# A change to a kernel

A Trainium2 kernel in Tile. Each change is traced through the code before it is run; then its result is given, and at the end why.

## The inputs

From the reference program:

~~~python
D_MODEL = 1024
BATCH = 1
SEQ = 512
DEPTH = 4
DEC_BATCH = 1
DEC_SEQ = 64
PAST_LEN = 256
CHUNK = 64
N_MIXERS = 3
N_A = (DEPTH + 2) // 3
N_B = (DEPTH + 1) // 3
N_C = DEPTH // 3
NORM_EPS = 1e-6
NEG_INF = -1e30
A_HEADS = 8
A_HEAD_DIM = D_MODEL // A_HEADS
A_WIDTH = A_HEADS * A_HEAD_DIM
A_BAND_CHUNKS = 9
A_REACH = (A_BAND_CHUNKS - 1) * CHUNK
A_REL_CLIP = 128
B_HEADS = 16
B_KV_HEADS = 4
B_HEAD_DIM = D_MODEL // B_HEADS
B_GROUP = B_HEADS // B_KV_HEADS
B_WIDTH = B_HEADS * B_HEAD_DIM
B_KV_WIDTH = B_KV_HEADS * B_HEAD_DIM
B_WINDOW = 128
B_BAND_CHUNKS = B_WINDOW // CHUNK + 1
B_REACH = B_WINDOW
C_HEADS = 16
C_NOPE = 64
C_ROPE = 32
C_QK = C_NOPE + C_ROPE
C_V = 64
C_Q_LORA = 512
C_KV_LORA = 256
C_WIDTH = C_HEADS * C_V
C_QBLOCK = 128
ROPE_THETA = 10000.0
kernel_name = 'hybrid_stream_encoder_step'
~~~

The reference program's inputs, by name, type and shape:

~~~text
x_prompt: float32 [1, 512, 1024]
x_sample: float32 [1, 64, 1024]
cache_a_k: float32 [2, 1, 256, 8, 128]
cache_a_v: float32 [2, 1, 256, 8, 128]
cache_b_k: float32 [1, 1, 128, 4, 64]
cache_b_v: float32 [1, 1, 128, 4, 64]
cache_c_kv: float32 [1, 1, 256, 256]
cache_c_kr: float32 [1, 1, 256, 32]
a_norm: float32 [2, 1024]
a_w_in: float32 [2, 1024, 4096]
a_q_norm: float32 [2, 128]
a_k_norm: float32 [2, 128]
a_rel_bias: float32 [2, 8, 257]
a_w_out: float32 [2, 1024, 1024]
b_norm: float32 [1, 1024]
b_w_in: float32 [1, 1024, 2560]
b_q_norm: float32 [1, 64]
b_k_norm: float32 [1, 64]
b_sinks: float32 [1, 16]
b_w_out: float32 [1, 1024, 1024]
c_norm: float32 [1, 1024]
c_w_in: float32 [1, 1024, 1824]
c_q_a_norm: float32 [1, 512]
c_w_qb: float32 [1, 512, 1536]
c_kv_a_norm: float32 [1, 256]
c_w_kvb: float32 [1, 256, 2048]
c_q_norm: float32 [1, 96]
c_k_norm: float32 [1, 96]
c_w_out: float32 [1, 1024, 1024]
~~~

## The kernel

This version passes the check below. Parts that the changes do not touch are left out, as marked.

~~~python
from contextlib import ExitStack
import numpy as np
import concourse.bass as bass
import concourse.tile as tile
from concourse import mybir
from concourse._compat import with_exitstack
F32 = mybir.dt.float32
F32R = mybir.dt.float32r
BF16 = mybir.dt.bfloat16
I32 = mybir.dt.int32
AF = mybir.ActivationFunctionType
ALU = mybir.AluOpType
AX = mybir.AxisListType.X
PSUM = bass.MemoryType.PSUM
D = 1024
KD = 8
SEQ = 512
DEC = 64
TOK = SEQ + DEC
PAST = 256
EPS = 1e-6
NEG = -1e30
WS = 4
QB = 4
QSB = 3
GP = {0: [2], 1: [3], 2: [4], 4: [5], 7: [6]}
POST = (6, 7)
CT = (7,)
WB = 8
BQ = 2
TT = [(0, 128), (128, 128), (256, 128), (384, 128), (512, 64)]
HALF = TOK // 2
WT = 2 * TOK + DEC
@with_exitstack
def encoder_step(ctx: ExitStack, tc: tile.TileContext, I, O):
    nc = tc.nc
    V, S, G, PE = nc.vector, nc.scalar, nc.gpsimd, nc.tensor
    ld = nc.sync.dma_start
    const = ctx.enter_context(tc.tile_pool(name="const", bufs=1))
    big = ctx.enter_context(tc.tile_pool(name="big", bufs=1))
    ogp = ctx.enter_context(tc.tile_pool(name="ogp", bufs=1))
    wp = ctx.enter_context(tc.tile_pool(name="wp", bufs=WB))
    work = ctx.enter_context(tc.tile_pool(name="work", bufs=2))
    tiny = ctx.enter_context(tc.tile_pool(name="tiny", bufs=6))
    ps = ctx.enter_context(tc.tile_pool(name="ps", bufs=2, space=PSUM))
    def sb(n, tag, bufs=None, dt=F32, pool=work):
        return pool.tile([128, n], dt, tag=tag, name=tag, bufs=bufs)
    def ps_mm():
        return ps.tile([128, 512], F32, tag="mm", name="mm", bufs=3)
    def ps_any(i):
        return ps_mm() if i % 5 < 3 else ps_s()
    def ps_s():
        return ps.tile([128, 512], F32, tag="s", name="s", bufs=2)
    def ps_t():
        return ps.tile([128, 512], F32, tag="t", name="t", bufs=2)
    def ps_o():
        return ps.tile([128, 512], F32, tag="o", name="o", bufs=1)
    def v3(ap, n):
        return ap.rearrange("p (a b) -> p a b", b=n)
    def v4(ap, m, n):
        return ap.rearrange("p (a b c) -> p a b c", b=m, c=n)
    def bc(ap, *shape):
        return ap.to_broadcast(list(shape))
    ident = sb(128, "ident", pool=const)
    flip = sb(128, "flip", pool=const)
    flip2 = sb(128, "flip2", pool=const)
    par = sb(32, "par", pool=const)
    der = sb(32, "der", pool=const)
    mhalf = sb(1, "mhalf", pool=const)
    V.memset(mhalf, -0.5)
    half = [sb(512, f"half{i}", pool=const) for i in range(2)]
    exz = sb(512, "exz", pool=const)
    for z in half:
        G.memset(z[DEC:], 0.0)
    G.memset(exz, 0.0)
    turn = [0]
    def rows_of(tn):
        if tn == 128:
            return sb(512, "qs", QSB)
        turn[0] ^= 1
        return half[turn[0]]
    ones = sb(128, "ones", pool=const)
    V.memset(ones, 1.0)
    rb = sb(TOK, "rb", pool=const)
    rr = sb(5, "rr", pool=const)
    ep = sb(5, "ep", pool=const)
    late = [None]
    weng = [V]
    def load_x(pool, src):
        xs = []
        for k in range(KD):
            xk = sb(TOK, f"x{k}", pool=pool)
            late[0] = ld(xk, src[128 * k : 128 * k + 128, :]).ins
            xs.append(xk)
        return xs
    def rstd(ss, tn, n, inv, t=None):
        r = sb(n, "nv", pool=tiny)[:tn]
        e = EPS if t is None else ep[:tn, t : t + 1]
        for lo, hi, f in inv if isinstance(inv, list) else [(0, n, inv)]:
            V.tensor_scalar(out=r[:, lo:hi], in0=ss[:, lo:hi], scalar1=f, scalar2=e, op0=ALU.mult, op1=ALU.add)
        G.tensor_tensor(out=r, in0=r, in1=bc(mhalf[:tn], tn, n), op=ALU.pow)
        return r
    def split(h, l, src, eng=None):
        S.activation(h, src, AF.Copy)
        (eng or G).tensor_tensor(out=l, in0=src, in1=h.bitcast(F32), op=ALU.subtract)
    def load_w(srcs, n, inner=None):
        w = sb(512, "ws", WS, pool=wp)
        c = 0
        for s in srcs:
            if inner:
                ld(v3(w[:, :n], inner), s)
            else:
                m = s.shape[-1]
                ld(w[:, c : c + m], s)
                c += m
        h = sb(512, "wh", dt=F32R, pool=wp)
        l = sb(512, "wl", dt=F32R, pool=wp)
        split(h[:, :n], l[:, :n], w[:, :n], weng[0])
        return h, l
    def load_chunk(w, cols, kn=KD):
        n = sum(c[1] for c in cols)
        return [load_w([w[128 * k : 128 * k + 128, c0 : c0 + cn] for c0, cn in cols], n) for k in range(kn)]
    def load_packed(w, c0, n):
        step = 512 // n
        pieces = []
        for k in range(0, KD, step):
            src = w[128 * k : 128 * (k + step), c0 : c0 + n].rearrange("(a p) c -> p a c", p=128)
            h, l = load_w([src], 512, n)
            pieces += [(h[:, n * i : n * i + n], l[:, n * i : n * i + n]) for i in range(step)]
        return pieces
    def lo_at(t0, nh):
        return nh if t0 == nh - DEC else nh + DEC + t0
    def mm_tok(xT, nh, t0, tn, pieces, n, p=None, c0=0, w0=0):
        p = p or ps_mm()
        last = len(pieces) - 1
        out = p[:, c0 : c0 + n]
        ws = slice(w0, w0 + n)
        for i, (h, l) in enumerate(pieces):
            if tn == 128:
                xh = xT[:, i, t0 : t0 + tn]
                xl = xT[:, i, nh + DEC + t0 : nh + DEC + t0 + tn]
                PE.matmul(out, xh, h[:, ws], start=(i == 0), stop=False)
                PE.matmul(out, xh, l[:, ws], start=False, stop=False)
                PE.matmul(out, xl, h[:, ws], start=False, stop=(i == last))
            else:
                xs = xT[:, i, nh - DEC : nh + DEC]
                PE.matmul(out, xs, h[:, ws], start=(i == 0), stop=False)
                PE.matmul(out, xs, l[:, ws], start=False, stop=(i == last))
        if tn == 128:
            return out
        lo = sb(512, "hl", 1)[:64, :n]
        S.activation(lo, out[64:128], AF.Copy)
        V.tensor_tensor(out=lo, in0=out[0:64], in1=lo, op=ALU.add)
        return lo
    def tr(out, in_, perm=None):
        PE.transpose(out, in_, perm or ident)
    def pairs_of(tn, n, w, op):
        qs = rows_of(tn) if tn == 128 else sb(512, "qs", QSB)
        pt = v3(ps_t()[:, : n * tn], tn)
        if tn == 128:
            op(v3(qs[:, : n * w], w), slice(0, n))
        else:
            for e in range(2):
                op(v3(qs[64 * e : 64 * e + 64, : n * w // 2], w), slice(e, n, 2))
        return qs, pt, 128 // tn
    def hl_evac(dst_h, dst_l, src):
        S.activation(dst_h, src, AF.Copy)
        V.tensor_tensor(out=dst_l, in0=src, in1=dst_h.bitcast(F32), op=ALU.subtract)
    def new_acc(pool):
        acc = sb(5 * 128, "acc", pool=pool)
        V.memset(acc[:, TOK:], 1.0)
        return acc
    def feed(k, xk, g, xT, pool, eng, acc):
        S.activation(xT[:, k, :TOK], xk, AF.Copy, scale=g[:, k : k + 1])
        V.scalar_tensor_tensor(out=xT[:, k, TOK + DEC :], in0=xk, scalar=g[:, k : k + 1], in1=xT[:, k, :TOK].bitcast(F32),
                               op0=ALU.mult, op1=ALU.subtract)
        S.activation(xT[:, k, TOK : TOK + DEC], xT[:, k, 2 * TOK :].bitcast(F32), AF.Copy)
        if k == 0:
            S.activation(acc[:, :TOK], xk, AF.Square, scale=1.0 / 32)
        else:
            sq = sb(TOK, "xsq", 2, pool=pool)
            S.activation(sq, xk, AF.Square, scale=1.0 / 32)
            eng.tensor_tensor(out=acc[:, :TOK], in0=acc[:, :TOK], in1=sq, op=ALU.add)
    def stats(pool, acc):
        pt = ps_t()
        for t in range(5):
            PE.matmul(pt[:, 2 * t : 2 * t + 2], acc[:, 128 * t : 128 * t + 128], ones[:, 0:2], start=True, stop=True)
        ve = sb(5, "ve", pool=tiny)
        V.tensor_scalar(out=ve, in0=v3(pt[:, :10], 2)[:, :, 0], scalar1=EPS, scalar2=None, op0=ALU.add)
        end = V.tensor_scalar(out=ep, in0=ve, scalar1=EPS, scalar2=None, op0=ALU.mult)
        G.tensor_tensor(out=rr, in0=ve, in1=bc(mhalf, 128, 5), op=ALU.pow)
        return end.ins
    def spread():
        for (a, b, ts) in ((0, SEQ, range(4)), (SEQ, TOK, (4,))):
            dg = sb(512, "ex", 4)
            for i, t in enumerate(ts):
                V.tensor_scalar(out=dg[:, 128 * i : 128 * i + 128], in0=ident, scalar1=rr[:, t : t + 1], scalar2=None, op0=ALU.mult)
            pb = ps_t()[:, : b - a]
            PE.matmul(pb, ones, dg[:, : b - a], start=True, stop=True)
            S.activation(rb[:, a:b], pb, AF.Copy)
    def og_tiles():
        pairs = [v3(sb(2 * TOK, f"o{b}", pool=ogp), TOK) for b in range(KD // 2)]
        return [p[:, m] for p in pairs for m in range(2)], pairs
    def big_xT():
        return v3(big.tile([128, KD * WT], F32R, tag="T", name="T"), WT)
    def gates(xT, w, c0, ogs, done=None):
        st = []
        def half(m, og, hf):
            if not st:
                st.append(load_packed(w, c0, 128 * len(ogs)))
            pieces = st[0]
            cs = slice(hf * HALF, hf * HALF + HALF)
            ls = slice(TOK + DEC + cs.start, TOK + DEC + cs.stop)
            p = ps_mm()[:, :HALF]
            for k, (h, l) in enumerate(pieces):
                wh = h[:, m * 128 : m * 128 + 128]
                wl = l[:, m * 128 : m * 128 + 128]
                PE.matmul(p, wh, xT[:, k, cs], start=(k == 0), stop=False)
                PE.matmul(p, wh, xT[:, k, ls], start=False, stop=False)
                PE.matmul(p, wl, xT[:, k, cs], start=False, stop=(k == KD - 1))
            zt = v3(sb(TOK, "sq", 2), HALF)
            z, th = zt[:, 0, :], zt[:, 1, :]
            V.tensor_tensor(out=z, in0=p, in1=rb[:, cs], op=ALU.mult)
            S.activation(th, z, AF.Tanh, scale=0.5)
            g = th if done else og[:, cs]
            V.scalar_tensor_tensor(out=g, in0=th, scalar=1.0, in1=z, op0=ALU.add, op1=ALU.mult)
            if done:
# ... lines 228 to 231 left out
    def run(units):
        for u in units:
            u()
    def mix(main, fill):
        n, f = len(main), 0
        for i, u in enumerate(main):
            u()
            while f < len(fill) * (i + 1) // n:
                fill[f]()
                f += 1
    def split_o(oT, b, src):
        S.activation(oT[:, b, :TOK], src, AF.Copy)
        (V if b % 2 == 0 else G).tensor_tensor(out=oT[:, b, TOK:], in0=src, in1=oT[:, b, :TOK].bitcast(F32), op=ALU.subtract)
# ... lines 245 to 261 left out
    def o_evac(dst, o_ps, has_gate=False):
        if has_gate:
            V.scalar_tensor_tensor(out=dst, in0=o_ps, scalar=0.5, in1=dst, op0=ALU.mult, op1=ALU.mult)
        else:
            S.activation(dst, o_ps, AF.Copy, scale=0.5)
    def layer_a(li, xT, first=None):
        w = I["a_w_in"][li]
        with tc.tile_pool(name=f"la{li}", bufs=1, reuse_waits="tile") as lp:
# ... lines 270 to 274 left out
                def unit(t, t0, tn):
                    if not st:
                        st.append(load_chunk(w, [(2048 + 512 * pp, 512)]))
                    if pp not in vs:
                        vs[pp] = v3(sb(5 * 512, "v", 2, pool=lp), 512)
                        G.memset(vs[pp][DEC:, 4, :], 0.0)
                    vt = vs[pp]
                    p = mm_tok(xT, TOK, t0, tn, st[0], 512, ps_any(t) if pieces else None)
                    S.activation(vt[:tn, t, :], p, AF.Copy, scale=rr[:tn, t : t + 1])
                    ld(O["av"][li, t0 : t0 + tn, 512 * pp : 512 * pp + 512], vt[:tn, t, :])
# ... lines 285 to 299 left out
                    def put(out, js):
                        V.tensor_tensor(out=out, in0=v3(p, 128)[:, js], in1=bc(r[:, js].unsqueeze(2), tn, out.shape[1], 128), op=ALU.mult)
# ... lines 302 to 319 left out
            def softmax_tail(e, tot, rows):
                ri = sb(1, "ri", pool=tiny)[:rows]
                V.reciprocal(ri, tot)
                V.tensor_scalar(out=e, in0=e, scalar1=ri, scalar2=None, op0=ALU.mult)
            R = I["a_rel"]
            def attn_units(pr):
# ... lines 326 to 328 left out
                def soft(s, bias, n, ex=None):
                    nm = sb(1, "nm", pool=tiny)
                    tot = sb(1, "tot", pool=tiny)
                    if ex is None:
                        ex = sb(512, "ex", 4)[:, :n]
                    V.tensor_tensor_reduce(out=ex, in0=s, in1=bias, scale=-1.0, scalar=1e38,
                                           op0=ALU.add, op1=ALU.min, accum_out=nm)
                    S.activation(ex, ex, AF.Exp, bias=nm, scale=-1.0, accum_out=tot)
                    softmax_tail(ex, tot, 128)
                    return ex
# ... lines 339 to 396 left out
                return heads + [sample]
            def gate(pr, done=lambda m: None):
                return gates(xT, w, 3072 + 256 * pr, ogs[2 * pr : 2 * pr + 2], done)
            run(v_units(0, first))
# ... lines 401 to 405 left out
            for p in range(4):
                fill = []
                if p < 3:
                    fill += qk_units(p + 1)
                if p == 1:
                    fill += v_units(1)
                if p > 0:
                    fill += gate(p - 1)
                mix(attn_units(p), fill)
        return ogs, lambda split: gate(3, lambda m: split(6 + m))
    def copy_caches(anchor):
        with tc.issue_after(anchor.ins):
            for la in range(2):
                ld(O["ak_c"][la], I["cache_a_k"][la, 0].rearrange("t h d -> t (h d)"))
                ld(O["av_c"][la], I["cache_a_v"][la, 0].rearrange("t h d -> t (h d)"))
            for nm in ("k", "v"):
                ld(O[f"b{nm}_c"], I[f"cache_b_{nm}"][0, 0, 64:].rearrange("t h d -> t (h d)"))
    def layer_b(xT):
        w = I["b_w_in"][0]
        with tc.tile_pool(name="lb", bufs=1, reuse_waits="tile") as lp:
            qg, kg = der[:, 2:3], par[:, 6:7]
            sk, sks, nsk, nsks = par[:, 8:24], par[:, 24:32], der[:, 8:24], der[:, 24:32]
            ogs, pairs = og_tiles()
            def rsb(n, tag, bufs=1):
                return sb(n, tag, bufs, dt=F32R, pool=lp)
            kh, kl = [v3(rsb(4 * SEQ, f"k{i}"), SEQ) for i in range(2)]
            kch, kcl = [v3(rsb(4 * 192, f"kc{i}"), 192) for i in range(2)]
            vt = v3(sb(5 * 256, "v", pool=lp), 256)
            G.memset(vt[DEC:, 4, :], 0.0)
            vc = sb(256, "vc", pool=lp)
            ld(vc, I["cache_b_v"][0, 0].rearrange("t h d -> t (h d)"))
            kst = v3(sb(512, "ex", 4), 128)
            with tc.issue_after(late[0]):
                for e in range(2):
                    ld(kst[64 * e : 64 * e + 64], I["cache_bkT"].rearrange("h p t -> p h t"))
            split(kch[:, :, :128], kcl[:, :, :128], kst)
            def hl(h, l, src, g):
                S.activation(h, src, AF.Copy, scale=g)
                V.scalar_tensor_tensor(out=l, in0=src, scalar=g, in1=h.bitcast(F32), op0=ALU.mult, op1=ALU.subtract)
            pieces = load_chunk(w, [(1024, 512)])
            for t, (t0, tn) in enumerate(TT):
                p = mm_tok(xT, TOK, t0, tn, pieces, 512)
                sq = sb(512, "sq", 2)[:tn, :256]
                S.activation(sq, p[:, :256], AF.Square)
                S.activation(vt[:tn, t, :], p[:, 256:], AF.Copy, scale=rr[:tn, t : t + 1])
                ss = sb(4, "nss", pool=tiny)[:tn]
                V.tensor_reduce(out=ss, in_=v3(sq, 64), axis=AX, op=ALU.add)
                r = rstd(ss, tn, 4, 1.0 / 64, t)
                qs = rows_of(tn)
                for d in range(2):
                    V.tensor_tensor(out=v4(qs[:tn], 2, 64)[:, :, d, :], in0=v3(p[:, :256], 64), in1=bc(r.unsqueeze(2), tn, 4, 64), op=ALU.mult)
                pt = v3(ps_t(), 128)
                for j in range(4):
                    tr(pt[:, j, :], qs[:, j * 128 : j * 128 + 128])
                if t < 4:
                    dh, dl = kh[:, :, t0 : t0 + tn], kl[:, :, t0 : t0 + tn]
                else:
                    dh, dl = kch[:, :, 128:], kcl[:, :, 128:]
                hl(dh, dl, pt[:, :, :tn], kg)
                if t > 2:
                    o0 = t0 - 384
                    ld(O["bv"][o0 : o0 + tn], vt[:tn, t, :])
                    st = v3(sb(512, "ex", 4), 128)[:64, :, :tn]
                    V.tensor_scalar(out=st, in0=pt[:64, :, :tn], scalar1=kg[:64], scalar2=None, op0=ALU.mult)
                    ld(O["bkT"].rearrange("h p t -> p h t")[:, :, o0 : o0 + tn], st)
            qTs = {}
            def q_units(g):
                w_ = []
                def unit(t, t0, tn):
                    if not w_:
                        w_.append(load_packed(w, g * 256, 256))
                        qTs[g] = v4(rsb(4 * SEQ, "q", BQ), 2, SEQ), v4(rsb(256, "qm", BQ), 2, DEC)
                    q, qm = qTs[g]
                    p = mm_tok(xT, TOK, t0, tn, w_[0], 256)
                    sq = sb(512, "sq", 2)[:tn, :256]
                    S.activation(sq, p, AF.Square)
                    ss = sb(4, "nss", pool=tiny)[:tn]
                    V.tensor_reduce(out=ss, in_=v3(sq, 64), axis=AX, op=ALU.add)
                    r = rstd(ss, tn, 4, 1.0 / 64, t)
                    def put(out, js):
                        i0, n = (js.start, 2) if js.step else (0, 4)
                        src, f = (p, r) if n == 4 else (p[:, 128 * i0 : 128 * i0 + 128], r[:, 2 * i0 : 2 * i0 + 2])
                        V.tensor_tensor(out=out.rearrange("p a (b c) -> p (a b) c", c=64), in0=v3(src, 64),
                                        in1=bc(f.unsqueeze(2), tn, n, 64), op=ALU.mult)
                    qs, pt, n = pairs_of(tn, 2, 128, put)
                    for i in range(2 // n):
                        tr(pt[:, i * n : i * n + n, :], qs[:, i * 128 : i * 128 + 128])
                    for e in range(2):
                        a, b = slice(64 * e, 64 * e + 64), slice(64 - 64 * e, 128 - 64 * e)
                        dst = q[:, e, :, t0 : t0 + tn] if t < 4 else qm[:, :, e, :]
                        S.activation(dst[a], pt[a, :, :tn], AF.Copy, scale=qg[a])
                        V.scalar_tensor_tensor(out=dst[b], in0=pt[a, :, :tn], scalar=qg[a], in1=dst[a].bitcast(F32),
                                               op0=ALU.mult, op1=ALU.subtract)
                return [lambda t=t, t0=t0, tn=tn: unit(t, t0, tn) for t, (t0, tn) in enumerate(TT)]
            def sink_tail(nm, sums, sinks, n):
                d = sb(n, "sd", pool=tiny)
                V.tensor_tensor(out=d, in0=nm, in1=sinks, op=ALU.add)
                e4 = sb(n, "se", pool=tiny)
                S.activation(e4, d, AF.Exp)
                V.tensor_tensor(out=d, in0=e4, in1=sums, op=ALU.add)
                ri = sb(n, "ri", pool=tiny)
                V.reciprocal(ri, d)
                return ri
            def attn_units(g):
                st = {}
                def head(t):
                    q = qTs[g][0]
                    if t == 0:
                        st["b"] = []
                        for e in range(2):
                            b_ = v3(sb(512, "bb", 3, pool=lp), 256)
                            ld(b_, I["bbias"][4 * g : 4 * g + 4].rearrange("(j e) p c -> e p j c", e=2)[e])
                            st["b"].append(b_)
                    biases = st["b"]
                    nk = 128 if t == 0 else 256
                    c0 = 0 if t == 0 else t - 1
                    nm = sb(4, "nm", pool=tiny)
                    sums = sb(4, "tot", pool=tiny)
                    exs = [v3(sb(512, "ex", 4), 256) for _ in range(2)]
                    ss = [v3(ps_s(), 256) for _ in range(2)]
                    for e in range(2):
                        for j in range(2):
                            qt = q[:, e, j, 128 * t : 128 * t + 128]
                            ks = slice(128 * c0, 128 * c0 + 256)
                            PE.matmul(ss[e][:, j, :], qt, kh[:, g, ks], start=True, stop=False)
                            PE.matmul(ss[e][:, j, :], qt, kl[:, g, ks], start=False, stop=True)
                    for e in range(2):
                        for j in range(2):
                            i = 2 * j + e
                            ex = exs[e][:, j, :nk]
                            V.tensor_tensor_reduce(out=ex, in0=ss[e][:, j, :nk], in1=biases[e][:, j, 256 - nk :], scale=-1.0,
                                                   scalar=nsk[:, 4 * g + i : 4 * g + i + 1], op0=ALU.add, op1=ALU.min,
                                                   accum_out=nm[:, i : i + 1])
                            S.activation(ex, ex, AF.Exp, bias=nm[:, i : i + 1], scale=-1.0, accum_out=sums[:, i : i + 1])
                    ri = sink_tail(nm, sums, sk[:, 4 * g : 4 * g + 4], 4)
                    for i in range(4):
                        e_ = exs[i % 2][:, i // 2, :nk]
                        V.tensor_scalar(out=e_, in0=e_, scalar1=ri[:, i : i + 1], scalar2=None, op0=ALU.mult)
                    ptl = []
                    for c in range(nk // 128):
                        pt = v4(ps_t(), 2, 128)
                        for e in range(2):
                            for j in range(2):
                                tr(pt[:, e, j, :], exs[e][:, j, 128 * c : 128 * c + 128])
                        pts = v4(sb(512, "pb", 5, pool=lp), 2, 128)
                        if c == 0:
                            S.activation(pts, pt, AF.Copy)
                        else:
                            V.tensor_copy(pts, pt)
                        ptl.append(pts)
                    st[t] = c0, ptl
                    if t % 2 == 1:
                        po = ps_o().rearrange("p (t j q) -> p t j q", t=2, j=2)
                        jobs = [(u, c, e) for u in (t, t - 1) for c in reversed(range(len(st[u][1]))) for e in range(2)]
                        def pv(u, c, e):
                            b0, tiles = st[u]
                            return PE.matmul(po[64 * e : 64 * e + 64, u % 2], vt[:, b0 + c, 64 * g : 64 * g + 64], tiles[c][:, e],
                                             start=(c == len(tiles) - 1), stop=(c == 0))
                        with tc.issue_after(pv(*jobs[0]).ins):
                            for job in jobs[1:]:
                                pv(*job)
                        for j in range(2):
                            o_evac(v3(ogs[2 * g + j][:, 128 * (t - 1) : 128 * (t + 1)], 128), po[:, :, j, :])
                def sample():
                    qm = qTs[g][1]
                    bs = v3(sb(384, "bs", 1, pool=lp), 192)
                    ld(bs, I["bbias_s"][2 * g : 2 * g + 2].rearrange("j p c -> p j c"))
                    s = v3(ps_s()[:, :384], 192)
                    nm = sb(2, "nm", pool=tiny)
                    sums = sb(2, "tot", pool=tiny)
                    exf = v3(exz, 256)
                    ex = exf[:, :, :192]
                    for j in range(2):
                        qt = qm[:, j].rearrange("p e q -> p (e q)")
                        PE.matmul(s[:, j, :], qt, kch[:, g, :], start=True, stop=False)
                        PE.matmul(s[:, j, :], qt, kcl[:, g, :], start=False, stop=True)
                    for j in range(2):
                        V.tensor_tensor_reduce(out=ex[:, j, :], in0=s[:, j, :], in1=bs[:, j, :], scale=-1.0,
                                               scalar=nsks[:, 2 * g + j : 2 * g + j + 1], op0=ALU.add, op1=ALU.min,
                                               accum_out=nm[:, j : j + 1])
                        S.activation(ex[:, j, :], ex[:, j, :], AF.Exp, bias=nm[:, j : j + 1], scale=-1.0, accum_out=sums[:, j : j + 1])
                    ri = sink_tail(nm, sums, sks[:, 2 * g : 2 * g + 2], 2)
                    for j in range(2):
                        V.tensor_scalar(out=ex[:, j, :], in0=ex[:, j, :], scalar1=ri[:, j : j + 1], scalar2=None, op0=ALU.mult)
                    pt = v4(ps_t(), 2, 128)
                    for j in range(2):
                        for c in range(2):
                            tr(pt[:, c, j, :], exf[:, j, 128 * c : 128 * c + 128])
                    pts = v4(sb(512, "pts", 2), 2, 128)
                    S.activation(pts, pt, AF.Copy)
                    po = v3(ps_o()[:, :128], 64)
                    for e in range(2):
                        r = slice(64 * e, 64 * e + 64)
                        PE.matmul(po[r], vc[:, 64 * g : 64 * g + 64], pts[:, 0, :, r], start=True, stop=False)
                    for e in range(2):
                        r = slice(64 * e, 64 * e + 64)
                        PE.matmul(po[r], vt[:, 4, 64 * g : 64 * g + 64], pts[:, 1, :, r], start=False, stop=True)
                    for j in range(2):
                        o_evac(ogs[2 * g + j][:, SEQ:], po[:, j, :])
                return [lambda t=t: head(t) for t in range(4)] + [sample]
            def gate(g, done=lambda m: None):
                return gates(xT, w, 1536 + 256 * g, ogs[2 * g : 2 * g + 2], done)
            G.memset(v3(exz, 256)[:, :, 192:], 0.0)
            run(q_units(0))
            spread()
            for g in range(4):
                fill = q_units(g + 1) if g < 3 else []
                if g > 0:
                    fill += gate(g - 1)
                mix(attn_units(g), fill)
            weng[0] = V
        return ogs, lambda split: gate(3, lambda m: split(6 + m))
        return ogs, lambda split: gate(3, lambda m: split(6 + m))
    def layer_c(xT):
        w = I["c_w_in"][0]
        with tc.tile_pool(name="lc", bufs=1, reuse_waits="tile") as lp:
            early = [sb(512, "ex", 4) for _ in range(3)]
            qag = early[2]
            ld(qag, I["c_q_a_norm"].to_broadcast([128, 512]))
            kvg = early[0][:, :256]
            ld(kvg, I["c_kv_a_norm"].to_broadcast([128, 256]))
            qgc = der[:, 3:4]
            cs = v3(sb(512, "sq", 2)[:, :160], 32)
            sn_ = v3(sb(512, "sq", 2)[:, :160], 32)
            for tab, nm in ((cs, "rope_cos"), (sn_, "rope_sin")):
                ld(tab[:, 0:4], I[nm][:SEQ].rearrange("(t p) c -> p t c", p=128))
                ld(tab[:64, 4], I[nm][SEQ:])
            tabs = {}
            for nm in ("c_q_norm", "c_k_norm"):
                gb = sb(32, f"gb{nm}", pool=lp)
                ld(gb, I[nm][:, 64:96].to_broadcast([128, 32]))
                if nm == "c_q_norm":
                    ta = v3(sb(5 * 32, "ta", pool=lp), 32)
                    tb = v3(sb(5 * 32, "tb", pool=lp), 32)
                else:
                    ta = v3(early[0][:, 256:416], 32)
                    tb = v3(early[1][:, :160], 32)
                for (sl, rows) in ((slice(0, 4), 128), (slice(4, 5), 64)):
                    n = sl.stop - sl.start
                    V.tensor_tensor(out=ta[:rows, sl], in0=cs[:rows, sl], in1=bc(gb[:rows].unsqueeze(1), rows, n, 32), op=ALU.mult)
                    for a, b in ((0, 16), (16, 0)):
                        V.tensor_tensor(out=tb[:rows, sl, a : a + 16], in0=sn_[:rows, sl, a : a + 16],
                                        in1=bc(gb[:rows, b : b + 16].unsqueeze(1), rows, n, 16), op=ALU.mult)
                tabs[nm] = (ta, tb)
            def rope(out, y, tab, t, tn, n, E=G):
                ta, tb = tab
                t1 = v3(sb(128, "r1", 1)[:tn, : 32 * n], 32)
                t2 = v3(sb(128, "r2", 1)[:tn, : 32 * n], 32)
                E.tensor_tensor(out=t1, in0=y, in1=bc(ta[:tn, t].unsqueeze(1), tn, n, 32), op=ALU.mult)
                for a, b in ((0, 16), (16, 0)):
                    E.tensor_tensor(out=t2[:, :, a : a + 16], in0=y[:, :, b : b + 16],
                                    in1=bc(tb[:tn, t, a : a + 16].unsqueeze(1), tn, n, 16), op=ALU.mult)
                E.tensor_tensor(out=out, in0=t1, in1=t2, op=ALU.add)
            lat = sb(8 * TOK + 4 * 832, "lat", dt=F32R, pool=lp)
            cq = v3(lat[:, : 4 * 2 * TOK], 2 * TOK)
            NK = 832
            ckv = v3(lat[:, 8 * TOK : 8 * TOK + 4 * NK], 2 * NK)
            kslot = [v3(sb(2 * NK, f"k{j}", pool=lp), NK) for j in range(2)]
            vslot = [v3(sb(7 * 128, f"v{j}", pool=lp), 128) for j in range(2)]
            for v_ in vslot:
                G.memset(v_[DEC:, 6, :], 0.0)
            krz = sb(32, "krz", pool=lp)
            G.memset(krz[DEC:], 0.0)
            G.memset(exz[:, 320:384], 0.0)
            pieces = load_chunk(w, [(0, 512)])
            for t, (t0, tn) in enumerate(TT):
                p = mm_tok(xT, TOK, t0, tn, pieces, 512)
                ss = sb(1, "nss", pool=tiny)[:tn]
                junk = sb(512, "sq", 2)[:tn]
                S.activation(junk, p, AF.Square, accum_out=ss)
                r = rstd(ss, tn, 1, 1.0 / 512, t)
                def put(out, js):
                    V.scalar_tensor_tensor(out=out, in0=v3(p, 128)[:, js], scalar=r, in1=v3(qag, 128)[:tn, js], op0=ALU.mult, op1=ALU.mult)
                c, pt, n = pairs_of(tn, 4, 128, put)
                for i in range(4 // n):
                    tr(pt[:, i * n : i * n + n, :], c[:, i * 128 : i * 128 + 128])
                l0 = lo_at(t0, TOK)
                hl_evac(cq[:, :, t0 : t0 + tn], cq[:, :, l0 : l0 + tn], pt[:, :, :tn])
            pieces = load_chunk(w, [(512, 288)])
            for t, (t0, tn) in enumerate(TT):
                p = mm_tok(xT, TOK, t0, tn, pieces, 288)
                ss = sb(2, "nss", pool=tiny)[:tn]
                junk = sb(512, "sq", 2)[:tn]
                S.activation(junk[:, :256], p[:, :256], AF.Square, accum_out=ss[:, 0:1])
                S.activation(junk[:, 256:288], p[:, 256:], AF.Square, accum_out=ss[:, 1:2])
                r = rstd(ss, tn, 2, [(0, 1, 1.0 / 256), (1, 2, 1.0 / 32)], t)
                cf = rows_of(tn)[:, :256]
                c = cf[:tn]
                V.scalar_tensor_tensor(out=c, in0=p[:, :256], scalar=r[:, 0:1], in1=kvg[:tn], op0=ALU.mult, op1=ALU.mult)
                y = sb(32, "y", 2)[:tn]
                V.tensor_scalar(out=y, in0=p[:, 256:], scalar1=r[:, 1:2], scalar2=None, op0=ALU.mult)
                kt = t if t < 4 else 6
                krf = sb(32, "kr", 2) if tn == 128 else krz
                kr = krf[:tn]
                rope(kr.unsqueeze(1), y.unsqueeze(1), tabs["c_k_norm"], t, tn, 1)
                ld(O["ckv"][t0 : t0 + tn], c)
                ld(O["ckr"][t0 : t0 + tn], kr)
                pt = v3(ps_t(), 128)
                for j in range(2):
                    tr(pt[:, j, :], cf[:, j * 128 : j * 128 + 128])
                tr(pt[:32, 2, :], krf)
                k0 = 128 * kt
                V.tensor_copy(kslot[0][64:96, 0, k0 : k0 + tn], pt[:32, 2, :tn])
                l0 = lo_at(k0, NK)
                S.activation(ckv[:, :, k0 : k0 + tn], pt[:, 0:2, :tn], AF.Copy)
                V.tensor_tensor(out=ckv[:, :, l0 : l0 + tn], in0=pt[:, 0:2, :tn],
                                in1=ckv[:, :, k0 : k0 + tn].bitcast(F32), op=ALU.subtract)
            cst = v3(sb(512, "sq", 2)[:, :512], 256)
            copy_caches(ld(cst, I["cache_ckvT"].rearrange("(k p) t -> p k t", p=128)))
            l0 = lo_at(SEQ, NK)
            split(ckv[:, :, 512:768], ckv[:, :, l0 : l0 + PAST], cst)
            ld(kslot[0][64:96, 0, 512:768], I["cache_ckrT"])
            for j, e in ((0, 1), (1, 0), (1, 1)):
                V.tensor_copy(kslot[j][64:96, e, :], kslot[0][64:96, 0, :])
            def q_units(g):
                st = {}
                def unit(t, t0, tn):
                    if not st:
                        st["w"] = load_chunk(I["c_w_qb"][0], [(384 * g, 384)], 4)
                        st["q"] = qs_[2 * g], qs_[2 * g + 1] = [v3(sb(2 * TOK, "q", QB, pool=lp), TOK) for _ in range(2)]
                    pieces, qT = st["w"], st["q"]
                    p = mm_tok(cq, TOK, t0, tn, pieces, 384)
                    rawf = rows_of(tn)[:, :384]
                    raw = rawf[:tn]
                    S.activation(raw, p, AF.Copy)
                    sq = sb(512, "sq", 2)[:tn, :384]
                    S.activation(sq, p, AF.Square)
                    ss = sb(8, "nss", pool=tiny)[:tn]
                    V.tensor_reduce(out=ss[:, 0:4], in_=v3(sq, 96)[:, :, :64], axis=AX, op=ALU.add)
                    V.tensor_reduce(out=ss[:, 4:8], in_=v3(sq, 96)[:, :, 64:], axis=AX, op=ALU.add)
                    r = rstd(ss, tn, 8, [(0, 4, 1.0 / 64), (4, 8, 1.0 / 32)])
                    qs = v3(raw, 96)
                    for (a, b, i) in ((0, 64, 0), (64, 96, 4)):
                        (V if a == 0 else G).tensor_tensor(out=qs[:, :, a:b], in0=qs[:, :, a:b], in1=bc(r[:, i : i + 4].unsqueeze(2), tn, 4, b - a), op=ALU.mult)
                    rope(qs[:, :, 64:], qs[:, :, 64:], tabs["c_q_norm"], t, tn, 4)
                    pt = v3(ps_t(), 128)
                    for j in range(4):
                        tr(pt[:96, j, :], v3(rawf, 96)[:, j, :])
                    for j in range(2):
                        S.activation(qT[j][:96, :, t0 : t0 + tn], pt[:96, 2 * j : 2 * j + 2, :tn], AF.Copy, scale=qgc[:96])
                return [lambda t=t, t0=t0, tn=tn: unit(t, t0, tn) for t, (t0, tn) in enumerate(TT)]
            kvw = {}
            def kv_units(pr):
                kT, vt = kslot[pr % 2], vslot[pr % 2]
                def unit(ts, tn):
                    if pr // 2 not in kvw:
                        kvw[pr // 2] = load_chunk(I["c_w_kvb"][0], [(256 * pr, 512)], 2)
                    pieces = kvw[pr // 2]
                    n = len(ts)
                    p = ps_mm()
                    for i, t in enumerate(ts):
                        r_ = mm_tok(ckv, NK, 128 * t, tn, pieces, 256, p, 256 * i, 256 * (pr % 2))
                    p = (p if n == 2 else r_)[:, : 256 * n]
                    p4 = v4(p, 2, 128)
                    rawf = rows_of(tn)[:, : 128 * n]
                    raw = rawf[:tn]
                    S.activation(v4(raw, 2, 64), p4[:, :, :, :64], AF.Copy)
                    sq = sb(512, "sq", 2)[:tn, : 128 * n]
                    S.activation(sq, raw, AF.Square)
                    S.activation(v4(vt[:tn, ts[0] : ts[0] + n, :].rearrange("p t c -> p (t c)"), 2, 64), p4[:, :, :, 64:], AF.Copy)
                    ss = sb(4, "nss", pool=tiny)[:tn, : 2 * n]
                    V.tensor_reduce(out=ss, in_=v3(sq, 64), axis=AX, op=ALU.add)
                    r = rstd(ss, tn, 2 * n, 1.0 / 64)
                    qs = raw
                    V.tensor_tensor(out=v3(qs, 64), in0=v3(qs, 64), in1=bc(r.unsqueeze(2), tn, 2 * n, 64), op=ALU.mult)
                    ptf = ps_t()
                    pt = ptf[:, : n * tn]
                    for i in range(n):
                        tr(ptf[:, 128 * i : 128 * i + 128], rawf[:, 128 * i : 128 * i + 128])
                    k0 = 128 * ts[0]
                    V.tensor_copy(kT[:64, 0, k0 : k0 + n * tn], pt[:64])
                    S.activation(kT[:64, 1, k0 : k0 + n * tn], pt[64:], AF.Copy)
                return [lambda ts=ts, tn=tn: unit(ts, tn) for ts, tn in (((0, 1), 128), ((2, 3), 128), ((4, 5), 128), ((6,), 64))]
            pall = [v3(sb(4 * SEQ, f"pa{e}", pool=lp), SEQ) for e in range(2)]
            cmask = sb(512, "cmask", pool=lp)
            G.memset(cmask, 0.0)
            G.memset(cmask[0:64, 448:512], NEG)
            def soft(s, n, mask):
                nm = sb(1, "nm", pool=tiny)
                ex = sb(512, "ex", 4)[:, :n] if mask else exz[:, :n]
                tot = sb(1, "tot", pool=tiny)
                if mask:
                    V.tensor_tensor_reduce(out=ex, in0=s, in1=cmask[:, 512 - n :], scale=-1.0, scalar=1e38,
                                           op0=ALU.add, op1=ALU.min, accum_out=nm)
                    S.activation(ex, ex, AF.Exp, bias=nm, scale=-1.0, accum_out=tot)
                else:
                    V.tensor_reduce(out=nm, in_=s, axis=AX, op=ALU.max, negate=True)
                    S.activation(ex, s, AF.Exp, bias=nm, accum_out=tot)
                ri = sb(1, "ri", pool=tiny)
                V.reciprocal(ri, tot)
                V.tensor_scalar(out=ex, in0=ex, scalar1=ri, scalar2=None, op0=ALU.mult)
                return ex
            def attn_units(blk):
                kT, vt = kslot[blk % 2], vslot[blk % 2]
                tmp, has = og[blk], blk not in POST
                def head(t, e):
                    qT = qs_[blk]
                    nk = 128 * (t + 1)
                    s = ps_s()[:, :nk]
                    PE.matmul(s, qT[:96, e, 128 * t : 128 * t + 128], kT[:96, e, :nk], start=True, stop=True)
                    ex = soft(s, nk, True)
                    pt = ps_t()[:, :nk]
                    for c in range(t + 1):
                        tr(pt[:, 128 * c : 128 * c + 128], ex[:, 128 * c : 128 * c + 128])
                    S.activation(pall[e][:, : t + 1, 128 * t : 128 * t + 128], v3(pt, 128), AF.Copy)
                    if e == 1 and t == 3:
                        po = ps_o()
                        for c in range(4):
                            for h in range(2):
                                PE.matmul(po[64 * h : 64 * h + 64, 128 * c :], vt[:, c, 64 * h : 64 * h + 64],
                                          pall[h][:, c, 128 * c :], start=(c == 0), stop=(c == 3))
                        o_evac(tmp[:, :SEQ], po, has)
                def sample():
                    qT = qs_[blk]
                    s = ps_s()[:, :320]
                    for e in range(2):
                        PE.matmul(s[64 * e : 64 * e + 64], qT[:96, e, SEQ:TOK], kT[:96, e, 512:832], start=True, stop=True)
                    soft(s, 320, False)
                    pt = v3(ps_t(), 128)
                    for c in range(3):
                        tr(pt[:, c, :], exz[:, 128 * c : 128 * c + 128])
                    pts = v3(sb(512, "pts", 2), 128)
                    S.activation(pts[:, 0:3, :], pt[:, 0:3, :], AF.Copy)
                    po = ps_o()[:, :64]
                    for c in range(3):
                        for e in range(2):
                            r = slice(64 * e, 64 * e + 64)
                            PE.matmul(po[r], vt[:, 4 + c, r], pts[:, c, r], start=(c == 0), stop=(c == 2))
                    o_evac(tmp[:, SEQ:], po, has)
                return [lambda t=t, e=e: head(t, e) for t in range(4) for e in range(2)] + [sample]
            og, _ = og_tiles()
            spread()
            qs_ = {}
            def gate(b, n=1, done=lambda m: None):
                return gates(xT, w, 800 + 128 * b, og[b : b + n], done if b in POST else None)
            mix(q_units(0) + kv_units(0), gate(0, 2))
            for p in range(8):
                fill = []
                if p < 7:
                    fill += kv_units(p + 1)
                if p < 6:
                    q = q_units(p // 2 + 1) if p % 2 == 0 else q
                    fill += q[:3] if p % 2 == 0 else q[3:]
                for b in GP.get(p, []):
                    fill += gate(b)
                mix(attn_units(p), fill)
        return og, lambda split: [u for b in CT for u in gate(b, done=lambda m: split(b))]
    layers = [("a", 0), ("b", 0), ("c", 0), ("a", 1)]
    gains = []
    for kind, li in layers:
        gains.append(sb(KD, f"g{kind}{li}", pool=const))
    def load_gain(i):
        kind, li = layers[i]
        ld(gains[i], I[f"{kind}_normT"][li])
# ... lines 860 to 862 left out
    with tc.tile_pool(name="xp0", bufs=1) as xp:
# ... lines 864 to 882 left out
    dp = ctx.enter_context(tc.tile_pool(name="dp", bufs=1, space=bass.MemoryType.DRAM))
    x_src = I["xT"]
    for i, (kind, li) in enumerate(layers):
# ... lines 886 to 891 left out
        x_new = dp.tile([D, TOK], F32, tag=f"xd{i}", name=f"xd{i}") if i < 3 else O["yT"]
        nxt = {}
        with tc.tile_pool(name=f"op{i}", bufs=1, reuse_waits="tile") as op:
# ... lines 895 to 897 left out
            def put(b):
                split_o(oT, b, ogs[b])
            def after(db, hf):
                rows = slice(128 * db, 128 * db + 128)
                if i == 3:
                    cs = slice(hf * HALF, hf * HALF + HALF)
                    ld(x_new[rows, cs], xs[db][:, cs])
                elif hf == 1:
                    if "xT" not in nxt:
                        nxt["xT"] = big_xT()
                    feed(db, xs[db], gains[i + 1], nxt["xT"], op, G, acc)
                    ld(x_new[rows], xs[db])
# ... lines 910 to 916 left out
        x_src = x_new
        xT = nxt.get("xT")
_OUTS = {
    "yT": (D, TOK),
# ... lines 921 to 954 left out
def kernel(**inputs):
# ... lines 956 to 972 left out
    wide = lambda v: np.tile(v, 128 // v.shape[0])
# ... lines 974 to 977 left out
    arrays["par"] = np.concatenate([np.stack(cols, 1), np.tile(sinks, (128, 1)),
# ... lines 979 to 981 left out
    ins = {k[3:]: nc.dram_tensor(k, v.shape, mybir.dt.from_np(v.dtype), kind="ExternalInput").ap() for k, v in arrays.items()}
    outs = {k: nc.dram_tensor(f"out_{k}", s, F32, kind="ExternalOutput").ap() for k, s in _OUTS.items()}
# ... lines 984 to 1011 left out
~~~

## The check

Each version is built for the chip and then run in the instruction-level simulator with its race detector on. The run must end, and the outputs must be finite and agree with the reference within bounds. A version can fail by a data race, a semaphore race, a deadlock, NaN or inf, wrong values, a read of memory that it has not written, or a refusal by the build. The simulator fills memory that was never written with NaN and refuses most reads of bytes that still belong to an earlier tile. Tile gives a tile its slot at its first write; tiles of one tag take their slots in the order in which the code first writes them, while other ready work may be reordered; a deadlock over slots is found when the kernel is built.

## Change 1, to the kernel above

~~~diff
--- before.py
+++ after.py
@@ -23,8 +23,8 @@
 WS = 4
 QB = 4
 QSB = 3
-GP = {0: [2], 1: [3], 2: [4], 4: [5], 7: [6]}
-POST = (6, 7)
+GP = {0: [2], 1: [3], 2: [4], 6: [5], 7: [6]}
+POST = (5, 6, 7)
 CT = (7,)
 WB = 8
 BQ = 2
@@ -610,8 +610,8 @@
             spread()
             for g in range(4):
                 fill = q_units(g + 1) if g < 3 else []
-                if g > 0:
-                    fill += gate(g - 1)
+                for b in {2: (0,), 3: (1, 2)}.get(g, ()):
+                    fill += gate(b)
                 mix(attn_units(g), fill)
             weng[0] = V
         return ogs, lambda split: gate(3, lambda m: split(6 + m))
~~~

### Trace

1. The diff by hunk.
 - `GP`: `gate(5)` of layer_c moves from the fill of p=4 to the fill of p=6. It touches og[5] (upper half of pair tile `o2`) and tags `wh`/`wl`/`ws`, `mm` and `sq`.
 - `POST` gains 5: `has` in `attn_units(5)` turns false, and `gate(5)` receives a `done` that is not None.
 - layer_b fill: g=1 loses `gate(0)`, g=2 has `gate(0)` in place of `gate(1)`, and g=3 has `gate(1)`, `gate(2)`. Same tags, with ogs[0..5].

2. Coverage in layer_c. `gate(0, 2)` serves blocks 0 and 1. GP then gives 2, 3, 4 at p=0, 1, 2, 5 at p=6 and 6 at p=7, and CT gives 7. Each block is gated exactly once.

3. Does attention 5 still read a gate that nobody has written? `tmp, has = og[blk], blk not in POST` gives has=False. `o_evac(tmp[:, :SEQ], po, has)` then takes `S.activation(dst, o_ps, AF.Copy, scale=0.5)`, which reads only PSUM. Head (t=3, e=1) writes columns 0..511 and sample writes 512..575, so all 576 columns of og[5] are written during p=5. No unwritten read remains there.

4. Does the gate at p=6 come after that write? `mix(attn_units(5), fill)` calls all nine main units before the loop reaches p=6. The halves of `gate(5)` are traced in p=6, covering columns 0..287 and 288..575. With `done` set, `g = th if done else og[:, cs]` puts the gate in the scratch tile. The multiplication into og lies in left-out lines 228 to 231; blocks 6 and 7 use that same branch with the same argument types. Algebra: the old form is 0.5·po·(1+th)·z in one evacuation; the new one stores 0.5·po first and the factor (1+th)·z is applied later. The 0.5 occurs once in either form, so the value agrees up to fp32 rounding.

5. Is `attn_units(6)`, which shares p=6 with `gate(5)`, touching the same bytes? It writes og[6], in pair `o3`; og[5] is `p[:, 1]` of `o2`. The regions are disjoint. `o2` takes its slot at the first write, `gate(4)` at p=2, as before. The later first write of og[5] does not change the order within any `o` tag, since each layer makes one tile per tag.

6. Weight slots in layer_c. `load_packed(w, c0, 128)` has step 4, so 2 loads. At p=4 the fill now has `kv_units(5)` (no load, because kvw[2] exists) and `q[:3]` (4 loads). p=5 has 2 loads for kvw[3] plus `q[3:]`. p=6 has `kv_units(7)`, which reuses kvw[3], then 2 loads for gate 5. Live at p=6: 2+2 of 8. The next loads are 2 for gate 6. No tile is read after eight newer ones of its tag, so no slot cycle forms. `ws` has 4 slots and each is freed by its own `split`.

7. layer_b order. ogs[0:2] are finished in g=0, and `gate(0)` runs in g=2. ogs[2:4] are finished in g=1, and `gate(1)` runs in g=3. ogs[4:6] are finished in g=2, and `gate(2)` runs in g=3. `gate(3)` is handed back in the returned lambda for blocks 6 and 7. The default `done=lambda m: None` is truthy, so every gate is of the post kind. All four occur once, each after its attention.

8. Could `gate(1)` and `gate(2)` in one fill exhaust `wh`? n=256 gives step 2, so 4 loads each. g=2 traces q_units(3) (4 loads) and gate 0 (4). g=3 traces gate 1 (4) into the slots of q_units(3), whose five units are already traced, and gate 2 (4) into those of gate 0, also finished. `st` is local to each `gates` call, and the halves of gate 1 precede those of gate 2, so eight live slots are the maximum. The fill of g=3 has gate units against five main units; `mix` ends at `len(fill) * 5 // 5`, so none is dropped. g=1 still has a fill of q_units(2), which fills qTs[2] before g=2.

9. Is xT or rb gone by the later time? Both are still read by the last gates (3 in b, 7 in c), after all moved ones; rb is rewritten only by a later `spread()`. PSUM `mm` (3) and scratch `sq` (2) are taken and released inside one half, so a moved half carries neither of them across units. The added operands have the shapes and engines of blocks 6 and 7, and no SBUF tile is added.

10. The output projection is partly left out. `put(b)` calls `split_o(oT, b, ogs[b])`. og[5] is complete when layer_c returns, as og[6] is, and CT is unchanged, so the deferred set stays {7}. Whether a hidden line reads POST cannot be told.

11. Forecast: no fault is met on the printed lines. The riskiest new access is the deferred multiplication of og[5] at p=6; it is closed by `has = blk not in POST` together with `done if b in POST else None`, both read from the same tuple, and by p=5 preceding p=6 in the loop. The remaining doubt is the hidden tail of `half` and the hidden projection lines.

Verdict before the run: it passes the check (chance of passing: 95 in 100).

### Result

The version passed the check. It also gave the right result on a Trainium2 chip.

## Why change 1 passed

A near version read memory that it had not written, or went out of bounds:

~~~text
RuntimeError: Attempt to read data for sbuf tensor o2_7629 (id: 1265) accessed memory that's potentially conflicting with
  - o2_3662 (line 47, id: 632)
~~~

From that version to this one:

~~~diff
--- before.py
+++ after.py
@@ -24,6 +24,6 @@
 QB = 4
 QSB = 3
-GP = {0: [2], 1: [3], 4: [4], 6: [5], 7: [6]}
-POST = (6, 7)
+GP = {0: [2], 1: [3], 2: [4], 6: [5], 7: [6]}
+POST = (5, 6, 7)
 CT = (7,)
 WB = 8
~~~

The version could most easily have broken at og[5]. `attn_units(5)` runs in p=5, while `gate(5)` now stands in the fill of p=6. With `has` true, `o_evac` multiplies into `in1=dst`, so it would need a gate not yet written. With 5 in `POST`, `blk not in POST` is false, and `S.activation(dst, o_ps, AF.Copy, scale=0.5)` reads only PSUM. The same tuple gives `gate(5)` its `done` branch.

The near version had `4: [4], 6: [5]` with `POST = (6, 7)`. Its block 5 reads og[5] in p=5, before any gate. Its block 4 is also too early: `mix` calls a main unit before its fill. With two halves per gate, p=4 has nine main and nine fill units, so `gate(4)` comes eighth and ninth, while head t=3, e=1 is the eighth main unit and evacuates first.

Both blocks lie in pair `o2`, the tensor the message names, whose bytes still belong to an earlier `o2`. The message does not say which half; block 4 is likely, being traced first. This version puts `gate(4)` at p=2 and makes block 5 a post gate. The rule comes from the code (a gate precedes attention unless its block is in `POST`); the message shows the refusal.

The trace in hindsight. The forecast was right. Step 3 decided it, with step 4 placing the gate after attention 5 and step 11 tying both uses to one tuple. The counts hold on recount: 2 loads for a gate of width 128, 4 for one of width 256, nine main units per block in layer_c, and halves of 288 columns. Steps 4 and 10 rested on left-out lines, the end of `half` and the projection, and said so; the pass in the simulator and the right result on the chip settle both doubts for this version. The trace noted `gate(4)` at p=2 only for coverage (step 2) and slot order (step 5), and did not name it as what keeps block 4 safe.

To carry over. When a gate moves to a later fill than its attention block, check that the block's evacuation no longer reads the gated tile. When both share one `mix`, count units, because each main unit runs before its share of the fill.
